# Expert loop of the MoE stage: reordering of scatter, token gather, down product and sigmoid, and the PSUM banks they share

A Trainium2 kernel in raw Bass, reviewed for correctness before it was run.

## The reference

~~~python
import math
import jax, jax.numpy as jnp
from jax import lax
import numpy as np
D_MODEL = 1024
BATCH = 1
SEQ = 256
DEPTH = 1
GRID_W = 64
MEM_LEN = 256
MEM_HEADS = 4
MEM_HEAD_DIM = 128
HEAD_DIM = 64
NA_HEADS = 8
NA_WIN_ROWS = 8
NA_WIN_COLS = 16
DIL_GROUPS = ((128, 1), (512, 4), (2048, 16))
DIL_HEADS_PER_GROUP = 4
DIL_HEADS = DIL_HEADS_PER_GROUP * len(DIL_GROUPS)
DIL_BLOCK = 128
T5_BUCKETS = 32
T5_MAX_DIST = 1024
N_EXPERTS = 32
TOP_K = 4
D_FF = D_MODEL
SWIGLU_ALPHA = 1.702
SWIGLU_LIMIT = 7.0
MOE_BLOCK = 128
RMS_EPS = 1e-6
NEG_INF = -1e30
N_BRANCH = 3
WIDTH_A = NA_HEADS * HEAD_DIM
WIDTH_B = DIL_HEADS * HEAD_DIM
WIDTH_B_OUT = DIL_HEADS_PER_GROUP * HEAD_DIM
WIDTH_C = MEM_HEADS * MEM_HEAD_DIM
IN_COLS = 3 * WIDTH_A + 3 * WIDTH_B + WIDTH_C + N_BRANCH * D_MODEL
kernel_name = "hybrid_gated_na_dilated_mem_moe_encoder"
def rms_norm(x, g):
    xf = x.astype(jnp.float32)
    y = xf * lax.rsqrt(jnp.mean(xf * xf, axis=-1, keepdims=True) + RMS_EPS)
    return (y * g.astype(jnp.float32)).astype(x.dtype)
def neighbourhood_attention(q, k, v, rpb):
    B, S, H, dh = q.shape
    rows = S // GRID_W
    wr = min(NA_WIN_ROWS, rows)
    wc = NA_WIN_COLS
    qg = q.reshape(B, rows, GRID_W, H, dh)
    kg = k.reshape(B, rows, GRID_W, H, dh)
    vg = v.reshape(B, rows, GRID_W, H, dh)
    col = jnp.arange(GRID_W)
    col_start = jnp.clip(col - wc // 2, 0, GRID_W - wc)
    col_idx = col_start[:, None] + jnp.arange(wc)[None, :]
    dc = col_idx - col[:, None]
    scale = dh ** -0.5
    def one_row(r):
        rs = jnp.clip(r - wr // 2, 0, rows - wr)
        k_rows = lax.dynamic_slice_in_dim(kg, rs, wr, axis=1)
        v_rows = lax.dynamic_slice_in_dim(vg, rs, wr, axis=1)
        k_win = k_rows[:, :, col_idx]
        v_win = v_rows[:, :, col_idx]
        q_r = lax.dynamic_index_in_dim(qg, r, axis=1, keepdims=False)
        s = jnp.einsum('bqhd,bnqchd->bhqnc', q_r, k_win).astype(jnp.float32) * scale
        dr = rs + jnp.arange(wr) - r
        bias = rpb[:, dr[None, :, None] + NA_WIN_ROWS - 1, dc[:, None, :] + NA_WIN_COLS - 1]
        s = s + bias[None].astype(jnp.float32)
        p = jax.nn.softmax(s.reshape(B, H, GRID_W, wr * wc), axis=-1)
        p = p.reshape(B, H, GRID_W, wr, wc).astype(v.dtype)
        return jnp.einsum('bhqnc,bnqchd->bqhd', p, v_win)
    out = lax.map(one_row, jnp.arange(rows))
    return out.transpose(1, 0, 2, 3, 4).reshape(B, S, H * dh)
def t5_bucket(rel):
    half = T5_BUCKETS // 2
    max_exact = half // 2
    ret = jnp.where(rel > 0, half, 0)
    n = jnp.abs(rel)
    nf = jnp.maximum(n, 1).astype(jnp.float32)
    large = max_exact + (jnp.log(nf / max_exact) / math.log(T5_MAX_DIST / max_exact)
                         * (half - max_exact)).astype(jnp.int32)
    large = jnp.minimum(large, half - 1)
    return ret + jnp.where(n < max_exact, n, large)
def dilated_group_attention(q, k, v, t5_bias, window, dil):
    B, S, H, dh = q.shape
    half = (window // 2) // dil
    L = S // dil
    def split(t):
        return t.reshape(B, L, dil, H, dh).transpose(0, 2, 1, 3, 4)
    qs, ks, vs = split(q), split(k), split(v)
    nb = -(-L // DIL_BLOCK)
    Lp = nb * DIL_BLOCK
    nk = DIL_BLOCK + 2 * half
    qs = jnp.pad(qs, ((0, 0), (0, 0), (0, Lp - L), (0, 0), (0, 0)))
    kp = jnp.pad(ks, ((0, 0), (0, 0), (half, Lp - L + half), (0, 0), (0, 0)))
    vp = jnp.pad(vs, ((0, 0), (0, 0), (half, Lp - L + half), (0, 0), (0, 0)))
    key_idx = jnp.arange(nb)[:, None] * DIL_BLOCK + jnp.arange(nk)[None, :]
    kb = kp[:, :, key_idx]
    vb = vp[:, :, key_idx]
    qb = qs.reshape(B, dil, nb, DIL_BLOCK, H, dh)
    s = jnp.einsum('brnqhd,brnkhd->brnhqk', qb, kb).astype(jnp.float32) * (dh ** -0.5)
    qi = jnp.arange(nb)[:, None] * DIL_BLOCK + jnp.arange(DIL_BLOCK)[None, :]
    ki = key_idx - half
    rel = ki[:, None, :] - qi[:, :, None]
    valid = (jnp.abs(rel) <= half) & (ki[:, None, :] >= 0) & (ki[:, None, :] < L)
    bias = t5_bias[t5_bucket(rel * dil)].astype(jnp.float32)
    s = s + bias.transpose(0, 3, 1, 2)[None, None]
    s = jnp.where(valid[None, None, :, None], s, NEG_INF)
    lse = jax.nn.logsumexp(s, axis=-1)
    p = jnp.exp(s - lse[..., None]).astype(v.dtype)
    o = jnp.einsum('brnhqk,brnkhd->brnqhd', p, vb)
    o = o.reshape(B, dil, Lp, H, dh)[:, :, :L].transpose(0, 2, 1, 3, 4).reshape(B, S, H, dh)
    lse = lse.transpose(0, 1, 2, 4, 3).reshape(B, dil, Lp, H)[:, :, :L]
    lse = lse.transpose(0, 2, 1, 3).reshape(B, S, H)
    return o, lse
def dilated_mixture(q, k, v, t5_bias):
    B, S, _, dh = q.shape
    G = DIL_HEADS_PER_GROUP
    outs, lses = [], []
    for gi, (window, dil) in enumerate(DIL_GROUPS):
        sl = slice(gi * G, (gi + 1) * G)
        o, l = dilated_group_attention(q[:, :, sl], k[:, :, sl], v[:, :, sl],
                                       t5_bias[:, sl], window, dil)
        outs.append(o)
        lses.append(l)
    w = jax.nn.softmax(jnp.stack(lses, axis=0), axis=0).astype(q.dtype)
    o = jnp.sum(w[..., None] * jnp.stack(outs, axis=0), axis=0)
    return o.reshape(B, S, G * dh)
def memory_attention(q, mk, mv):
    B, S, H, dh = q.shape
    s = jnp.einsum('bshd,bmhd->bhsm', q, mk).astype(jnp.float32) * (dh ** -0.5)
    p = jax.nn.softmax(s, axis=-1).astype(mv.dtype)
    return jnp.einsum('bhsm,bmhd->bshd', p, mv).reshape(B, S, H * dh)
def moe_ffn(h, router_w, router_b, w_gu, b_gu, w_dn, b_dn):
    N, D = h.shape
    logits = (h @ router_w).astype(jnp.float32) + router_b.astype(jnp.float32)
    top_val, top_idx = lax.top_k(logits, TOP_K)
    top_w = jax.nn.softmax(top_val, axis=-1)
    A = N * TOP_K
    e_flat = top_idx.reshape(-1)
    tok_flat = jnp.repeat(jnp.arange(N, dtype=jnp.int32), TOP_K)
    w_flat = top_w.reshape(-1)
    order = jnp.argsort(e_flat)
    e_sorted = e_flat[order]
    counts = jnp.bincount(e_flat, length=N_EXPERTS)
    starts = jnp.cumsum(counts) - counts
    padded = (counts + MOE_BLOCK - 1) // MOE_BLOCK * MOE_BLOCK
    pad_ends = jnp.cumsum(padded)
    pad_starts = pad_ends - padded
    dest = pad_starts[e_sorted] + (jnp.arange(A) - starts[e_sorted])
    n_slots = (-(-A // MOE_BLOCK)) * MOE_BLOCK + N_EXPERTS * MOE_BLOCK
    n_blocks = n_slots // MOE_BLOCK
    slot_tok = jnp.zeros((n_slots,), jnp.int32).at[dest].set(tok_flat[order])
    slot_w = jnp.zeros((n_slots,), h.dtype).at[dest].set(w_flat[order].astype(h.dtype))
    block_expert = jnp.minimum(
        jnp.searchsorted(pad_ends, jnp.arange(n_blocks) * MOE_BLOCK, side='right'), N_EXPERTS - 1)
    xs = h[slot_tok].reshape(n_blocks, MOE_BLOCK, D)
    def expert_block(args):
        xb, e = args
        gu = xb @ w_gu[e] + b_gu[e]
        g = jnp.minimum(gu[:, :D_FF], SWIGLU_LIMIT)
        u = jnp.clip(gu[:, D_FF:], -SWIGLU_LIMIT, SWIGLU_LIMIT)
        a = (u + 1.0) * (g * jax.nn.sigmoid(SWIGLU_ALPHA * g))
        return a @ w_dn[e] + b_dn[e]
    ys = lax.map(expert_block, (xs, block_expert)).reshape(n_slots, D)
    return jnp.zeros_like(h).at[slot_tok].add(ys * slot_w[:, None])
def setup_inputs(seed: int = 0) -> dict:
    key = jax.random.key(seed)
    ks = jax.random.split(key, 24)
    f32 = jnp.float32
    nrm = lambda k, shape, s: jax.random.normal(k, shape, f32) * s
    L = DEPTH
    return {
        "x": nrm(ks[0], (BATCH, SEQ, D_MODEL), 1.0),
        "mem": nrm(ks[1], (BATCH, MEM_LEN, D_MODEL), 1.0),
        "attn_norm_g": 1.0 + nrm(ks[2], (L, D_MODEL), 0.02),
        "mem_norm_g": 1.0 + nrm(ks[3], (L, D_MODEL), 0.02),
        "w_in": nrm(ks[4], (L, D_MODEL, IN_COLS), D_MODEL ** -0.5),
        "w_mem_kv": nrm(ks[5], (L, D_MODEL, 2 * WIDTH_C), D_MODEL ** -0.5),
        "na_rpb": nrm(ks[6], (L, NA_HEADS, 2 * NA_WIN_ROWS - 1, 2 * NA_WIN_COLS - 1), 0.2),
        "t5_rel_bias": nrm(ks[7], (T5_BUCKETS, DIL_HEADS), 0.2),
        "w_branch_a": nrm(ks[8], (L, WIDTH_A, D_MODEL), WIDTH_A ** -0.5),
        "w_branch_b": nrm(ks[9], (L, WIDTH_B_OUT, D_MODEL), WIDTH_B_OUT ** -0.5),
        "w_branch_c": nrm(ks[10], (L, WIDTH_C, D_MODEL), WIDTH_C ** -0.5),
        "w_out": nrm(ks[11], (L, D_MODEL, D_MODEL), D_MODEL ** -0.5),
        "ffn_norm_g": 1.0 + nrm(ks[12], (L, D_MODEL), 0.02),
        "router_w": nrm(ks[13], (L, D_MODEL, N_EXPERTS), D_MODEL ** -0.5),
        "router_b": nrm(ks[14], (L, N_EXPERTS), 0.01),
        "expert_w_gate_up": nrm(ks[15], (L, N_EXPERTS, D_MODEL, 2 * D_FF), D_MODEL ** -0.5),
        "expert_b_gate_up": nrm(ks[16], (L, N_EXPERTS, 2 * D_FF), 0.02),
        "expert_w_down": nrm(ks[17], (L, N_EXPERTS, D_FF, D_MODEL), D_FF ** -0.5),
        "expert_b_down": nrm(ks[18], (L, N_EXPERTS, D_MODEL), 0.02),
        "final_norm_g": 1.0 + nrm(ks[19], (D_MODEL,), 0.02),
    }
def reference(x, mem, attn_norm_g, mem_norm_g, w_in, w_mem_kv, na_rpb, t5_rel_bias,
              w_branch_a, w_branch_b, w_branch_c, w_out, ffn_norm_g, router_w, router_b,
              expert_w_gate_up, expert_b_gate_up, expert_w_down, expert_b_down, final_norm_g):
    B, S, D = x.shape
    M = mem.shape[1]
    split_points = list(np.cumsum([WIDTH_A, WIDTH_A, WIDTH_A, WIDTH_B, WIDTH_B, WIDTH_B, WIDTH_C])[:])
    for l in range(DEPTH):
        h = rms_norm(x, attn_norm_g[l])
        proj = h @ w_in[l]
        qa, ka, va, qb, kb, vb, qc, gate_logits = jnp.split(proj, split_points, axis=-1)
        qa = qa.reshape(B, S, NA_HEADS, HEAD_DIM)
        ka = ka.reshape(B, S, NA_HEADS, HEAD_DIM)
        va = va.reshape(B, S, NA_HEADS, HEAD_DIM)
        qb = qb.reshape(B, S, DIL_HEADS, HEAD_DIM)
        kb = kb.reshape(B, S, DIL_HEADS, HEAD_DIM)
        vb = vb.reshape(B, S, DIL_HEADS, HEAD_DIM)
        qc = qc.reshape(B, S, MEM_HEADS, MEM_HEAD_DIM)
        gates = jax.nn.sigmoid(gate_logits.astype(jnp.float32)).astype(x.dtype)
        gates = gates.reshape(B, S, N_BRANCH, D)
        m = rms_norm(mem, mem_norm_g[l])
        mk, mv = jnp.split(m @ w_mem_kv[l], 2, axis=-1)
        mk = mk.reshape(B, M, MEM_HEADS, MEM_HEAD_DIM)
        mv = mv.reshape(B, M, MEM_HEADS, MEM_HEAD_DIM)
        y_a = neighbourhood_attention(qa, ka, va, na_rpb[l]) @ w_branch_a[l]
        y_b = dilated_mixture(qb, kb, vb, t5_rel_bias) @ w_branch_b[l]
        y_c = memory_attention(qc, mk, mv) @ w_branch_c[l]
        merged = gates[:, :, 0] * y_a + gates[:, :, 1] * y_b + gates[:, :, 2] * y_c
        x = x + merged @ w_out[l]
        h = rms_norm(x, ffn_norm_g[l])
        y = moe_ffn(h.reshape(B * S, D), router_w[l], router_b[l], expert_w_gate_up[l],
                    expert_b_gate_up[l], expert_w_down[l], expert_b_down[l])
        x = x + y.reshape(B, S, D)
    return rms_norm(x, final_norm_g)
_drawn_inputs = setup_inputs
def setup_inputs(seed=0):
    import zlib
    import numpy as np
    out = dict(_drawn_inputs(seed))
    spreads = {}
    factors = {'mem_norm_g': 5.021,
     'expert_b_gate_up': 5.124,
     'expert_b_down': 5.932,
     'final_norm_g': 8.055,
     'na_rpb': 2.867,
     't5_rel_bias': 6.426,
     'router_b': 3.416}
    for name, (base, spread) in spreads.items():
        noise = np.random.default_rng([zlib.crc32(name.encode()), seed]).standard_normal(out[name].shape)
        drawn = base * np.exp(spread * noise) if base else spread * noise
        out[name] = __import__('jax').numpy.asarray(drawn.astype(out[name].dtype))
    for name, factor in factors.items():
        out[name] = (out[name] * factor).astype(out[name].dtype)
    return out
~~~

## The kernel before

This version passed the check below.

Parts that the change does not touch are left out, as marked.

~~~python
import math
from contextlib import ExitStack
import numpy as np
import concourse.bass as bass
from concourse import mybir
F32 = mybir.dt.float32
F32R = mybir.dt.float32r
I32 = mybir.dt.int32
ALU = mybir.AluOpType
ACT = mybir.ActivationFunctionType
AX_X = mybir.AxisListType.X
P = 128
D = 1024
KC = D // P
S = 256
T = S // P
MEM = 256
GRID_W, WIN_COLS, WIN_ROWS = 64, 16, 8
NA_HEADS, HD = 8, 64
DIL = (1, 4, 16)
DIL_WINDOW = (128, 512, 2048)
GROUP_HEADS = 4
DIL_HEADS = GROUP_HEADS * len(DIL)
MEM_HEADS, MEM_HD = 4, 128
T5_BUCKETS, T5_MAX_DIST = 32, 1024
EXPERTS, TOP_K = 32, 4
ALPHA, LIMIT, EPS = 1.702, 7.0, 1e-6
NEG = -1e30
SENTINEL = -3e38
REPLACED = -3.2e38
NO_SLOT = 4096.0
BLK = 64
CHUNK = 2048
RING = 20
ARENA = 47600
MEM_V_SLOT, SCORE_SLOT, GATE_SLOT, QK_SLOT = 7, 8, 10, 17
FRONT_SLOT, FRONT_RING = 12, 4
HIGH_SLOTS = (11, 16)
LATE = {40: 1, 41: 0}
IMAGES = 3
EXPERT_CHUNKS = 12
MAX_OVERFLOW = S * TOP_K // BLK
REL = 2 * S
IMG = 2 * P + 2
SLOTS_W = 256
FRONT = ([("mem", i) for i in range(4)] + [("in", i) for i in (15, 16)] + [("in", i) for i in range(15)]
# ... lines 47 to 50 left out
NF = len(FRONT)
OUT0 = NF - 4
assert tuple(LATE) == (NF - 2, NF - 1)
LAST_A, ONLY_B = FRONT.index(("branch_a", 1)), FRONT.index(("branch_b", 0))
WIDE = (("mem", 2), ("in", 4), ("in", 12), ("in", 17), ("in", 19), ("in", 25))
WIDE_FIRST = [i for i, chunk in enumerate(FRONT) if chunk in WIDE]
WIDE_LAST = [i + 1 for i in WIDE_FIRST]
assert all(FRONT[i + 1] == (FRONT[i][0], FRONT[i][1] + 1) for i in WIDE_FIRST)
PLAIN = [sum(not kind.startswith("branch") for kind, _ in FRONT[:i]) for i in range(NF + 1)]
MERGE_BANK = (6, 7, 2, 3)
OUT_BANK = ((PLAIN[OUT0] % 2, (PLAIN[OUT0] + 1) % 2), (6, 7))
UNITS = [("C", 0, 0), ("C", 1, 0)] + [("A", j, 0) for j in range(4)] + [("B", j, g) for j in range(2) for g in range(3)]
NU = len(UNITS)
OUTPUT_OF = [0, 1, 2, 3, 4, 5, 6, 6, 6, 7, 7, 7]
LAST_OF_B = (8, 11)
SCALE_AT = {4: 2, 5: 3, 6: 4, 7: 5, 8: 6, 11: 7}
TURN_LAG, PV_LAG = 3, 4
WARM = 18
LOW_ON_DVE = 1
STEP_AFTER = {6: 0, 7: 1, 10: 2, 11: 3, 12: 4, 13: 5, 18: 6, 19: 7, 20: 8, 22: 9, 23: 10, 24: 11, 27: 12, 28: 13, 29: 14,
              30: 15}
T5_STORE_AFTER = 11
EARLY_UNITS, EARLY_DIVIDE = 2, 9
STEP_SLOT = {s: i for i, s in STEP_AFTER.items()}
DOWN_BIAS_AT = {10: (0, 0), 11: (0, 1), 12: (1, 0), 13: (1, 1)}
IMAGE_AFTER = {u: 9 if u < 2 + IMAGES else STEP_SLOT[u - IMAGES] + FRONT_RING for u in range(2, NU)}
EARLY_AFTER = {8: (0, 21), 12: (2,), 16: (4,), 20: (6,), 34: (8,), 36: (27,), 38: (17,)}
RAW_LAP = {12: 37, 13: 38}
FIRST_LAP = {10: 39, 14: 40, 16: 40, 18: 40, 19: NF}
FIRST_LONG = 5
LENT_TO = 6
LENT = tuple(EXPERT_CHUNKS * LENT_TO + j for j in (1, 2, 3))
ASIDE = (1, 7)
AHEAD = tuple(RING + c for c in ASIDE)
QK_DONE, QKV_DONE = {"C": 6, "A": 10, "B": 18}, {"C": 6, "A": 12, "B": 21}
QKT = {0: 8, 1: 10, 2: 12, 3: 14, 6: 16, 7: 18, 8: 20, 9: 22, 10: 0, 11: 2, 15: 4, 16: 6}
V_COL = {4: 0, 5: 256, 12: 512, 13: 768, 14: 1024}
Q_SCALE = {0: HD ** -0.5, 1: HD ** -0.5, 6: HD ** -0.5, 7: HD ** -0.5, 8: HD ** -0.5,
           15: MEM_HD ** -0.5, 16: MEM_HD ** -0.5}
GATE_BRANCH = {**{i: (1, i - 17) for i in range(17, 21)}, **{i: (0, i - 25) for i in range(25, 29)},
# ... lines 91 to 103 left out
PART_PAIRS = ((0, 0), (1, 0), (0, 1))
# ... lines 105 to 127 left out
TRANSFERS = transfers()
def last_unit_of(o):
    return max(u for u in range(NU) if OUTPUT_OF[u] == o)
def build(nc, t):
# ... lines 132 to 139 left out
    t5_scratch = nc.dram_tensor("t5_scratch", [DIL_HEADS, REL], F32, kind="Internal").ap()
    with ExitStack() as ctx:
        def sb(name, shape, dt=F32):
            return ctx.enter_context(nc.sbuf_tensor(name, shape, dt))
        def sem(name):
            return ctx.enter_context(nc.semaphore(name))
# ... lines 146 to 222 left out
        XT = nc.alloc_sbuf_tensor_at("gathered_T", [P, 2, KC, 2 * BLK], F32, offset=h_at)
# ... lines 224 to 232 left out
        WT = moe(2, S)
# ... lines 234 to 257 left out
        ps = ctx.enter_context(nc.psum_tensor("ps", [P, 8, 512], F32))
# ... lines 259 to 296 left out
        routed, count_ps, count_in = sem("routed"), sem("count_ps"), sem("count_in")
        P_ready, gathered, XT_ready = sem("P_ready"), sem("gathered"), sem("XT_ready")
        PW_ready, WT_ps, WT_ready = sem("PW_ready"), sem("WT_ps"), sem("WT_ready")
        gate_ready, gu_drained, sig_ready = sem("gate_ready"), sem("gu_drained"), sem("sig_ready")
        prod_ready, act_ready = sem("prod_ready"), sem("act_ready")
        aT_ps, aT_ready, y_ready = sem("aT_ps"), sem("aT_ready"), sem("y_ready")
        sums_done = sem("sums_done")
        final_ready, half_squares, half_mean = sem("final_ready"), sem("half_squares"), sem("half_mean")
# ... lines 305 to 321 left out
        lent_pieces = {LENT[2]: [behind_work[:, 512 * i:512 * (i + 1)] for i in range(4)],
                       LENT[0]: [bias_flat[:, 0:512], bias_flat[:, 512:1024], until_ranked[:], until_routed],
                       LENT[1]: [x_flat[:, 512 * i:512 * (i + 1)] for i in range(4)],
                       ASIDE[1]: [WT.rearrange("p a s -> p (a s)"), up_c, sig, aT.rearrange("p f s -> p (f s)")],
                       ASIDE[0]: [gate_c, *(XT[:, 1, 4 * i:4 * i + 4, :].rearrange("p k s -> p (k s)") for i in range(2)), two_parts]}
        def ring_piece(r, i):
            return ring[:, r, 512 * i:512 * (i + 1)]
        def piece(c, i):
            return lent_pieces[c][i] if c in lent_pieces else ring_piece(ring_slot(c), i)
        LAST_WEIGHTS_BANK = 1
        def fills_through(c):
            return front_fills(ring_slot(c)) + sum(ring_slot(b) == ring_slot(c) for b in TRANSFERS if b <= c and b not in lent_pieces)
        ALL_CHUNKS = EXPERTS * EXPERT_CHUNKS
# ... lines 335 to 356 left out
        def _(sp):
# ... lines 358 to 444 left out
            for c, used in FIRST_LAP.items():
                if used == NF:
# ... lines 447 to 449 left out
                    lend(ASIDE[0], 0, 1, gate_c)
                    lend(ASIDE[0], 1, 2, XT[:, 1].rearrange("p k s -> p (k s)"))
                    lend(ASIDE[0], 3, 1, two_parts)
                    lend(ASIDE[1], 0, 1, lent_pieces[ASIDE[1]][0])
# ... lines 454 to 512 left out
        def _(pe):
# ... lines 514 to 781 left out
            open_with_x(1, 0).then_inc(sums_open, 1)
            def gather_half(half, width, bank=3, ks=range(4)):
                for k in ks:
                    for tt in range(T):
                        last = mm(ps[:, bank, k * P:k * P + width], xn[:, tt, (4 * half + k) * P:(4 * half + k + 1) * P],
                                  P_pair[:, tt, 0:width], tt == 0, tt == T - 1)
                if 3 in ks:
                    last.then_inc(gathered, 1)
            def scatter(wt_slot, by_bank=None):
                for tt in range(T):
                    for hn in range(2):
                        if by_bank and tt + hn:
                            last.then_inc(by_bank, 1)
                        last = mm(ps[:, 4 + 2 * tt + hn, :], WT[64 * hn:64 * hn + 64, wt_slot, tt * P:(tt + 1) * P],
                                  y_sb[64 * hn:64 * hn + 64, :], False, False, skip_group_check=True)
                if by_bank:
                    last.then_inc(by_bank, 1)
            def bias_rows(pick_slot, first=True):
                for b in range(2):
                    mm(ps[:, b, :], pick[:, pick_slot, :], bias_parts[:, b, :], first, False, skip_group_check=True)
            def gate_up(weights, k, xt, first=False):
                for b in range(2):
                    for h in range(2):
                        last = mm(ps[64 * h:64 * h + 64, b, :], xt[:, k, :],
                                  weights(2 * b + h), first, k == KC - 1,
                                  skip_group_check=True)
                last.then_inc(chunk_used, 1)
            def turn_weights(bank=3):
                for tt in range(T):
                    last = nc.tensor.transpose(ps[:, bank, tt * P:(tt + 1) * P], PW[:, tt, :], ident[:])
                last.then_inc(WT_ps, 1)
            def turn_act():
                for f in range(4):
                    last = nc.tensor.transpose(ps[:, 2, f * P:(f + 1) * P], sig.rearrange("p (q f) -> p f q", f=4)[:, f, :], ident[:])
                last.then_inc(aT_ps, 1)
            def down(slot, j, bank):
                for kk in range(2):
                    k = 2 * (j - KC) + kk
                    for hn in range(2):
                        last = mm(ps[64 * hn:64 * hn + 64, bank, :], aT[:, k % 4, BLK * (k // 4):BLK * (k // 4) + BLK],
                                  ring[:, slot, kk * D + 512 * hn:kk * D + 512 * (hn + 1)],
                                  k == 0, k == KC - 1)
                last.then_inc(chunk_used, 1)
            def turn_selected():
                pe.wait_ge(wsel_ready, 1)
                for tt in range(T):
                    nc.tensor.transpose(ps[0:EXPERTS, 3, tt * P:(tt + 1) * P], w_sel[:, tt, :], ident[:]
                                        ).then_inc(wT_ps if tt else WT_ps, 1)
            def add_down_bias(tt, hn):
                pe.wait_ge(b_dn_in, 16)
                mm(ps[:, 4 + 2 * tt + hn, :], wT_sel[:, tt * P:(tt + 1) * P], b_dn[:, 512 * hn:512 * (hn + 1)],
                   False, False, skip_group_check=True)
            pe.wait_ge(P_ready, 1)
            pe.wait_ge(normed, 2)
            pe.wait_ge(tile_normed, 1)
            gather_half(0, 2 * BLK)
            pe.wait_ge(count_in, 1)
            gather_half(1, 2 * BLK, 2, (0, 1))
            def weights_landed(c):
                if c in lent_pieces:
                    pe.wait_ge(lent_in[c], {ASIDE[0]: 48, ASIDE[1]: 32, LENT[0]: 48, LENT[1]: 32, LENT[2]: 16}[c])
                else:
                    pe.wait_ge(landed[ring_slot(c)], 16 * fills_through(c))
            def down_products(n, bank):
                pe.wait_ge(aT_ready, n + 1)
                for j in range(KC, EXPERT_CHUNKS):
                    if n == EXPERTS - 2 and j == KC + 2:
                        pe.wait_ge(gu_drained, EXPERTS + 1)
                        pe.wait_ge(PW_ready, EXPERTS)
                        turn_weights(LAST_WEIGHTS_BANK)
                    c = down_chunk(n) + j - KC
                    if c in TRANSFERS:
                        weights_landed(c)
                    down(ring_slot(c), j, bank)
            for n in range(EXPERTS):
                xt = XT[:, n // 2 % 2, :, BLK * (n % 2):BLK * (n % 2) + BLK]
                if n == 1:
                    pe.wait_ge(P_ready, 2)
                    pe.wait_ge(wT_ok, 1)
                    gather_half(0, 2 * BLK)
                if n:
                    pe.wait_ge(gu_drained, n + 1)
                    pe.wait_ge(pick_ready, n + 1)
                    bias_rows(n % 2)
                if n == 0:
                    pe.wait_ge(XT_ready, 1)
                elif n % 2 == 0:
                    pe.wait_ge(XT_ready, n + 2)
                for k in range(KC):
                    c = gate_up_chunk(n) + k
                    if c in TRANSFERS:
                        weights_landed(c)
                    if n == 0 and k == 4:
                        pe.wait_ge(XT_ready, 2)
                    gate_up(lambda i: piece(c, i), k, xt, n == 0 and k == 0)
                    if n == 0 and k == 2:
                        gather_half(1, 2 * BLK, 2, (2, 3))
                    if n == 0 and k == 3:
                        turn_selected()
                    if k == 3:
                        if n == 0:
                            pe.wait_ge(bias_ready, 1)
                            pe.wait_ge(pick_ready, 1)
                            bias_rows(0, False)
                        if n == 1:
                            pe.wait_ge(act_ready, 1)
                            turn_act()
                        if n >= 2:
                            pe.wait_ge(y_ready, n - 1)
                            scatter((n - 2) % 2)
                        if n in DOWN_BIAS_AT:
                            add_down_bias(*DOWN_BIAS_AT[n])
                        if n >= 1:
                            pe.wait_ge(PW_ready, n)
                            if n == 1:
                                pe.wait_ge(XT_ready, 3)
                            turn_weights()
                    if k == 5 and 1 <= n and n + 2 < EXPERTS:
                        pe.wait_ge(P_ready, n // 2 + 2)
                        pe.wait_ge(WT_ready, n)
                        gather_half(n % 2, 2 * BLK)
                if n >= 1:
                    if n + 2 < EXPERTS:
                        pe.wait_ge(XT_ready, n + 3)
                    else:
                        pe.wait_ge(WT_ready, n)
                    down_products(n - 1, 3)
                    pe.wait_ge(act_ready, n + 1)
                    turn_act()
            pe.wait_ge(y_ready, EXPERTS - 1)
            scatter((EXPERTS - 2) % 2)
            down_products(EXPERTS - 1, 0)
            pe.wait_ge(WT_ready, EXPERTS)
            pe.wait_ge(y_ready, EXPERTS)
            scatter(1, sums_done)
            n_over = pe.value_load(ovf[0:1, MAX_OVERFLOW:MAX_OVERFLOW + 1], min_val=0, max_val=MAX_OVERFLOW)
            with pe.If(0 < n_over):
                with pe.Fori(0, MAX_OVERFLOW) as b:
                    with pe.If(b < n_over):
                        n = b + EXPERTS
                        pe.wait_ge(P_ready, b + (EXPERTS // 2 + 1))
                        for half in range(2):
                            pe.wait_ge(XT_ready, b * 2 + (EXPERTS + half))
                            gather_half(half, BLK)
                        pe.wait_ge(XT_ready, b * 2 + (EXPERTS + 2))
                        pe.wait_ge(pick_ready, b + (EXPERTS + 1))
                        pe.wait_ge(gu_drained, n + 1)
                        bias_rows(1)
                        for k in range(KC):
                            if k % 2 == 0:
                                pe.wait_ge(landed[ring_slot(k)], (b + overflow_fills(k)) * 16)
                            gate_up(lambda i: ring_piece(ring_slot(k), i), k, XT[:, 0, :, 0:BLK])
                            if k == 3:
                                pe.wait_ge(PW_ready, n + 1)
                                turn_weights()
                        pe.wait_ge(WT_ready, n + 1)
                        pe.wait_ge(act_ready, n + 1)
                        turn_act()
                        pe.wait_ge(aT_ready, n + 1)
                        for j in range(KC, EXPERT_CHUNKS):
                            if j % 2 == 0:
                                pe.wait_ge(landed[ring_slot(j)], (b + overflow_fills(j)) * 16)
                            down(ring_slot(j), j, 3)
                        pe.wait_ge(y_ready, n + 1)
                        scatter(1, overflow_added)
        @block.scalar
        def _(act):
            def square_sums(src, junk, m, arrive=None):
                for tt in range(T):
                    if arrive:
                        act.wait_ge(arrive[tt], 16)
                    last = nc.scalar.activation(junk[:, tt, :], src[:, tt, :], ACT.Square, accum_out=sumsq[:, m, tt:tt + 1])
                last.then_inc(sq_done, 1)
                act.wait_ge(sq_done, m)
                nc.scalar.activation(rstd[:, m, :], sumsq[:, m, :], ACT.Sqrt, scale=1.0 / D, bias=eps[:, 0:1]
                                     ).then_inc(std_ready, 1)
            def high_of_turned(parts, turn_no, gain, banks, first=0):
                for q, bank in enumerate(banks, first):
                    act.wait_ge(turned, 4 * turn_no + q + 1)
                    for k in (2 * q, 2 * q + 1):
                        last = nc.scalar.mul(parts[:, 0, k, :], ps[:, bank, (k % 2) * S:(k % 2 + 1) * S],
                                             g_cols[:, gain * KC + k:gain * KC + k + 1])
                    last.then_inc(h_high, 1)
            def high_of_merged(q):
                act.wait_ge(turned, 8 + q + 1)
                nc.scalar.copy(mergedHL[:, q // 2, 0, 2 * (q % 2):2 * (q % 2) + 2, :],
                               ps[:, MERGE_BANK[q], :].rearrange("p (k t) -> p k t", k=2)).then_inc(h_high, 1)
            def high_part(i):
                front_landed(act, i)
                if i >= 2:
                    act.wait_ge(chunk_used, i - 1)
                for h in range(2):
                    half = slice(h * CHUNK // 2, (h + 1) * CHUNK // 2)
                    nc.scalar.copy(high_of(i)[:, half], raw_of(i)[:, half]).then_inc(high_ready, 1)
            act.wait_ge(eps_ready, 1)
            nc.scalar.activation(sumsq[:, 3, 0:1], eps[:], ACT.Sqrt)
            for tt in range(T):
                act.wait_ge(mem_in[tt], 16)
                nc.scalar.activation(mem_n[:, tt, :], mem_raw[:, tt, :], ACT.Square, accum_out=sumsq[:, 0, tt:tt + 1]
                                     ).then_inc(mem_squared, 1)
                act.wait_ge(mem_squared, tt + 1)
                nc.scalar.activation(rstd[:, 0, tt:tt + 1], sumsq[:, 0, tt:tt + 1], ACT.Sqrt, scale=1.0 / D, bias=eps[:, 0:1]
                                     ).then_inc(mem_std, 1)
            act.wait_ge(gcols_ok, 1)
            high_of_turned(mHL, 0, 0, range(4, 8))
            act.wait_ge(high_ready, 2)
            high_part(1)
            act.wait_ge(x_in, 16)
            square_sums(x, xn, 1)
            def exps(u):
                kind, j, g = UNITS[u]
                o = OUTPUT_OF[u]
                act.wait_ge(max_ready, o + 1)
                for hh in range(2):
                    for tt in range(T):
                        p = scores[:, u % 4, hh, tt, 0:P if own_parity(u) else S]
                        last = nc.scalar.activation(p, p, ACT.Exp, bias=neg_max[:, o, 2 * hh + tt:2 * hh + tt + 1],
                                                    accum_out=exp_sum[:, u, 2 * hh + tt:2 * hh + tt + 1])
                last.then_inc(exp_done, 1)
            def divide(u):
                o = OUTPUT_OF[u]
                act.wait_ge(inverse_ready, o + 1)
                for hh in range(2):
# ... lines 1005 to 1044 left out
                            act.wait_ge(branch_evac, 2)
                    src = ps[:, PLAIN[i] % 2, :].rearrange("p (t c) -> p t c", t=2)
                    if kind == "mem":
                        if n < 2:
                            e = nc.scalar.copy(mkT[:, 2 * n:2 * n + 2, :], src)
                        else:
                            e = nc.scalar.copy(mv[:, :, (n - 2) * 256:(n - 1) * 256], src)
                    elif n in Q_SCALE and n < 15:
                        e = nc.scalar.mul(qkT[:, QKT[n]:QKT[n] + 2, :].rearrange("p b (t q) -> p b t q", t=T),
                                          reversed_tiles(src), Q_SCALE[n])
                    elif n in QKT:
                        e = nc.scalar.mul(qkT[:, QKT[n]:QKT[n] + 2, :], src, Q_SCALE.get(n, 1.0))
                    elif n in V_COL:
                        e = nc.scalar.copy(v[:, :, V_COL[n]:V_COL[n] + 256], src)
                    else:
                        buf, c = GATE_BRANCH[n]
                        e = nc.scalar.activation(gate_cols(buf, c * 256, 256), src, ACT.Sigmoid)
                    e.then_inc(front_evac, 1)
                if merging:
                    q = i - ONLY_B - 1
                    high_of_merged(q)
                    high_part(i + 2)
                    if i == OUT0 - 1:
                        high_part(OUT0 + 2)
                        high_of_merged(3)
                        nc.scalar.activation(sumsq[:, 3, 0:1], eps[:], ACT.Sqrt)
                if i in STEP_AFTER:
                    s = STEP_AFTER[i]
                    u = s - TURN_LAG
                    if 0 <= u < NU:
                        act.wait_ge(probs_turned, u + 1)
                        if u >= 2:
                            act.wait_ge(pv_done, u - 1)
                        k = 1 if own_parity(u) else T
                        nc.scalar.copy(pT[:, u % 2, 1, 0:k], ps[:, 7, 0:k * S].rearrange("p (k q) -> p k q", k=k)).then_inc(pT_act, 1)
                    if s < NU and s == last_unit_of(OUTPUT_OF[s]):
                        for w in range(NU):
                            if OUTPUT_OF[w] == OUTPUT_OF[s] and w not in LAST_OF_B:
                                exps(w)
                    u = s - PV_LAG
                    if 0 <= u < NU and u == last_unit_of(OUTPUT_OF[u]):
                        o = OUTPUT_OF[u]
                        act.wait_ge(pv_done, u + 1)
                        high, _, src = output_parts(o)
                        nc.scalar.copy(high, src).then_inc(out_high, 1)
            def squares(tt, half, evacuated):
                act.wait_ge(front_evac, PLAIN[OUT0] + evacuated)
                if tt or half:
                    act.wait_ge(square_parts, 2 * half + tt)
                nc.scalar.activation(ps[:, OUT_BANK[0][0], :], x[:, tt, 512 * half:512 * half + 512], ACT.Square,
                                     accum_out=part_sums[:, tt, half:half + 1]).then_inc(square_parts, 1)
            squares(0, 0, 1)
            squares(1, 0, 2)
            act.wait_ge(x1_turned, 1)
            nc.scalar.copy(x1T[:, 0:2, :], ps[:, 2, :].rearrange("p (k t) -> p k t", k=2)).then_inc(x1T_act, 1)
            squares(0, 1, 3)
            act.wait_ge(x1_turned, 2)
            nc.scalar.copy(x1T[:, 4:8, 0:P], ps[:, 4, :].rearrange("p (k t) -> p k t", k=4))
            act.wait_ge(x1_turned, 3)
            nc.scalar.copy(x1T[:, 4:6, P:2 * P], ps[:, 5, 0:2 * P].rearrange("p (k t) -> p k t", k=2)).then_inc(x1T_act, 1)
            squares(1, 1, 5)
            act.wait_ge(sums_ready, 1)
            nc.scalar.activation(rstd[:, 2, :], sumsq[:, 2, :], ACT.Sqrt, scale=1.0 / D, bias=eps[:, 0:1]).then_inc(std_ready, 1)
            act.wait_ge(rstd_ready, 1)
            act.wait_ge(parts_ps, 1)
            nc.scalar.mul(by_row(xn, 1), rows_of(x, 1), rstd[:, 2, 1:2]).then_inc(tile_normed, 1)
            act.wait_ge(top_ready, 1)
            for tt in range(T):
                last = nc.scalar.activation(prob[:, tt, :], logits[:, tt, 0:EXPERTS], ACT.Exp, bias=neg_top[:, tt:tt + 1])
            last.then_inc(probs_exp, 1)
            act.wait_ge(bias_in, 64)
            nc.scalar.copy(bias_parts[:], bias_raw[:]).then_inc(bias_high, 1)
            def move_gathered(half, xt, width, count_before, bank=3):
                act.wait_ge(gathered, count_before + 1)
                for k in range(4):
                    c = 4 * half + k
                    last = nc.scalar.mul(xt[:, c, 0:width], ps[:, bank, k * P:k * P + width],
                                         g_cols[:, 3 * KC + c:3 * KC + c + 1])
                last.then_inc(XT_ready, 1)
            for half in range(2):
                move_gathered(half, XT[:, 0], 2 * BLK, half, 3 - half)
            def move_weights(n, wt_slot, bank=3):
                act.wait_ge(WT_ps, n + 2)
                nc.scalar.copy(WT[:, wt_slot, :], ps[:, bank, 0:S]).then_inc(WT_ready, 1)
            def sigmoid(n):
                act.wait_ge(gate_ready, n + 1)
                nc.scalar.activation(sig, gate_c, ACT.Sigmoid, scale=ALPHA).then_inc(sig_ready, 1)
            def move_down(chunks, bank, n):
                act.wait_ge(chunk_used, chunks + NF)
                act.wait_ge(prod_ready, n + 1)
                act.wait_ge(sig_ready, n + 1)
                nc.scalar.copy(y_sb, ps[:, bank, :]).then_inc(y_ready, 1)
            for n in range(EXPERTS):
                if n:
                    move_weights(n - 1, (n - 1) % 2)
                if n == 0:
                    sigmoid(n)
                if n + 2 < EXPERTS:
                    move_gathered(n % 2, XT[:, (n // 2 + 1) % 2], 2 * BLK, n + 2)
                if n:
                    sigmoid(n)
                if n == EXPERTS - 1:
                    move_weights(EXPERTS - 1, (EXPERTS - 1) % 2, LAST_WEIGHTS_BANK)
                if n:
                    move_down(down_chunk(n - 1) + 4, 3, n)
            n_over = act.value_load(ovf[0:1, MAX_OVERFLOW:MAX_OVERFLOW + 1], min_val=0, max_val=MAX_OVERFLOW)
            with act.If(0 < n_over):
                with act.Fori(0, MAX_OVERFLOW) as b:
                    with act.If(b < n_over):
                        for half in range(2):
                            move_gathered(half, XT[:, 0], BLK, b * 2 + (EXPERTS + half))
                        move_weights(b + EXPERTS, 1)
                        sigmoid(b + EXPERTS)
                        move_down(b * EXPERT_CHUNKS + (ALL_CHUNKS + EXPERT_CHUNKS), 3, b + EXPERTS)
                        act.wait_ge(overflow_added, b * 4 + 4)
                        nc.scalar.copy(b_tmp[:, 1, 0:1], eps[:])
            nc.scalar.activation(b_tmp[:, 0, 0:1], eps[:], ACT.Sqrt)
            for tt in range(T):
                for h in range(2):
                    cols = slice(512 * h, 512 * h + 512)
                    act.wait_ge(sums_done, 2 * tt + h + 1)
                    if tt and h:
                        act.wait_ge(gained, 1)
                    last = nc.scalar.activation(sig if tt and h else final[:, tt, cols], ps[:, 4 + 2 * tt + h, :], ACT.Square,
                                                accum_out=part_sums[:, tt, h:h + 1])
                    last.then_inc(half_squares, 1)
                act.wait_ge(half_squares, 2 * tt + 2)
                act.wait_ge(half_mean, tt + 1)
                nc.scalar.activation(rstd[:, 3, tt:tt + 1], part_sums[:, tt, 1:2], ACT.Sqrt, scale=1.0 / D,
                                     bias=sumsq[:, 3, tt:tt + 1]).then_inc(std_ready, 1)
            act.wait_ge(rstd_final, 2)
            act.wait_ge(gained, 1)
            nc.scalar.mul(final[:, 1, 512:D], final[:, 1, 512:D], rstd[:, 3, 1:2]).then_inc(act_scaled, 1)
        @block.vector
        def _(dve):
            vec = nc.vector
            links = [0]
            def link(i):
                links[0] += 1
                i.then_inc(dve_chain, 1)
                dve.wait_ge(dve_chain, links[0])
            def normalise(src, dst, m):
                dve.wait_ge(std_ready, m)
                link(vec.reciprocal(rstd[:, m, :], rstd[:, m, :]))
                for tt in range(T):
                    last = vec.tensor_scalar(dst[:, tt, :], src[:, tt, :], rstd[:, m, tt:tt + 1], None, ALU.mult)
                last.then_inc(normed, 1)
            def low_of_turned(parts, turn_no, gain, banks, first=0):
                for q, bank in enumerate(banks, first):
                    dve.wait_ge(h_high, 4 * turn_no + q + 1)
                    high = parts[:, 0, 2 * q:2 * q + 2, :].bitcast(F32)
                    src = ps[:, bank, :].rearrange("p (k t) -> p k t", k=2)
                    for k in range(2):
                        c = gain * KC + 2 * q + k
                        last = vec.scalar_tensor_tensor(parts[:, 1, 2 * q + k, :], src[:, k, :], g_cols[:, c:c + 1],
                                                        high[:, k, :], ALU.mult, ALU.subtract)
                    last.then_inc(h_low, 1)
            def low_of_merged(q):
                dve.wait_ge(h_high, 8 + q + 1)
                ks = slice(2 * (q % 2), 2 * (q % 2) + 2)
                vec.tensor_tensor(mergedHL[:, q // 2, 1, ks, :], ps[:, MERGE_BANK[q], :].rearrange("p (k t) -> p k t", k=2),
                                  mergedHL[:, q // 2, 0, ks, :].bitcast(F32), ALU.subtract).then_inc(h_low, 1)
            def merge(y, gate_buf, lo, width, add):
                m, g = xn[:, :, lo:lo + width], gate_cols(gate_buf, lo, width)
                if not add:
                    return vec.tensor_tensor(m, g, y, ALU.mult)
                link(vec.tensor_tensor(g, g, y, ALU.mult))
                return vec.tensor_tensor(m, m, g, ALU.add)
            vec.memset(eps[:], EPS).then_inc(eps_ready, 1)
            vec.memset(ones, 1.0).then_inc(ones_ready, 1)
            for tt in range(T):
                dve.wait_ge(mem_std, tt + 1)
                link(vec.reciprocal(rstd[:, 0, tt:tt + 1], rstd[:, 0, tt:tt + 1]))
                vec.tensor_scalar(mem_n[:, tt, :], mem_raw[:, tt, :], rstd[:, 0, tt:tt + 1], None, ALU.mult).then_inc(mem_normed, 1)
            dve.wait_ge(gcols_ps, 1)
            vec.tensor_copy(g_cols[:], ps[:, 3, 0:4 * KC]).then_inc(gcols_ok, 1)
            for h in range(2):
                if h:
                    front_landed(dve, 0)
                else:
                    dve.wait_ge(first_half_in, 16)
                half = slice(h * CHUNK // 2, (h + 1) * CHUNK // 2)
                vec.tensor_copy(high_of(0)[:, half], raw_of(0)[:, half]).then_inc(high_ready, 1)
            dve.wait_ge(gcols_ok, 1)
            low_of_turned(mHL, 0, 0, range(4, 8))
            dve.wait_ge(high_ready, 2 * LOW_ON_DVE + 2)
            front_landed(dve, LOW_ON_DVE)
            half = slice(CHUNK // 2, CHUNK)
            vec.tensor_tensor(low_of(LOW_ON_DVE)[:, half], raw_of(LOW_ON_DVE)[:, half], high_of(LOW_ON_DVE)[:, half].bitcast(F32),
                              ALU.subtract).then_inc(low_by_dve, 1)
            normalise(x, xn, 1)
            low_of_turned(hHL, 1, 1, range(4, 8))
            dve.wait_ge(t5_ps, 1)
            vec.tensor_copy(t5_rows, ps[0:DIL_HEADS, 7, :]).then_inc(t5_copied, 1)
            for i, (kind, n) in enumerate(FRONT):
# ... lines 1240 to 1376 left out
            keys_at[1] = slice(1, 2)
            gather_matrix(BLK, BLK, iota[:, 0:BLK]).then_inc(P_ready, 1)
            dve.wait_ge(count_ps, 1)
            vec.tensor_copy(count, ps[:, 2, 0:EXPERTS]).then_inc(count_in, 1)
# ... lines 1381 to 1411 left out
            def expert(n, key_tile, slots, e, chunks, pick_next=None):
# ... lines 1413 to 1428 left out
                dve.wait_ge(aT_ps, n + 1)
                vec.tensor_copy(aT, ps[:, 2, :].rearrange("p (f s) -> p f s", f=4)).then_inc(aT_ready, 1)
            for n in range(EXPERTS):
                if n % 2 == 0 and n + 2 < EXPERTS:
                    dve.wait_ge(gathered, n + 2)
                    for a in range(2):
                        keys_at[1] = slice(n + 2 + a, n + 3 + a)
                        last = gather_matrix(BLK * a, BLK, iota[:, 0:BLK])
                    last.then_inc(P_ready, 1)
                expert(n, keys, iota[:, 0:BLK], slice(n, n + 1), NF + gate_up_chunk(n) + KC,
                       (n + 1) % 2 if n + 1 < EXPERTS else None)
            dve.wait_ge(chunk_used, ALL_CHUNKS + NF)
            vec.tensor_copy(y_sb, ps[:, 0, :]).then_inc(y_ready, 1)
            dve.wait_ge(routed, 1)
            n_over = dve.value_load(ovf[0:1, MAX_OVERFLOW:MAX_OVERFLOW + 1], min_val=0, max_val=MAX_OVERFLOW)
            with dve.If(0 < n_over):
                dve.wait_ge(iota_in, 32)
                with dve.Fori(0, MAX_OVERFLOW) as b:
                    with dve.If(b < n_over):
# ... lines 1448 to 1450 left out
                        keys_at[0], keys_at[1] = okeys, bass.ds(e_b, 1)
                        gather_matrix(0, BLK, slots).then_inc(P_ready, 1)
                        pick_rows(1, bass.ds(e_b, 1))
                        expert(b + EXPERTS, okeys, slots, bass.ds(e_b, 1),
# ... lines 1455 to 1480 left out
def constants():
# ... lines 1482 to 1499 left out
    return {"pick": pick.reshape(P, 2, EXPERTS + 1), "bucket_onehot": onehot, "group_of_head": group, "na_mask": na_mask, "ident": np.eye(P, dtype=np.float32),
            "stack4": np.tile(np.eye(EXPERTS, dtype=np.float32), (4, 1)),
            "earlier": np.triu(np.ones((P, P), np.float32), 1), "iota": np.arange(D, dtype=np.float32)}
_DIRECT = ["x", "mem", "w_in", "w_mem_kv", "t5_rel_bias", "w_branch_a", "w_branch_b", "w_branch_c", "w_out", "router_w",
           "router_b", "expert_w_gate_up", "expert_b_gate_up", "expert_w_down", "expert_b_down", "final_norm_g"]
def kernel(**inputs):
# ... lines 1506 to 1519 left out
    t = {n: nc.dram_tensor(f"in_{n}", a.shape, mybir.dt.from_np(a.dtype), kind="ExternalInput").ap()
         for n, a in arrays.items()}
    t["out"] = nc.dram_tensor("out_0", (1, S, D), F32, kind="ExternalOutput").ap()
# ... lines 1523 to 1526 left out
~~~

## The change

The change shortens the chain of waits in the steady state of the expert loop. From expert 2 on, the gather for a coming pair moves from PSUM bank 3 to bank 2, after the gate/up products, so its evacuation can overlap the down products that use bank 3. The scatter of expert n-2 moves from chunk 3 to chunk 6, giving ScalarE more time to produce `y_sb`. ScalarE runs the sigmoid before evacuating the gather, so the activation is ready sooner.

~~~diff
--- before.py
+++ after.py
@@ -885,28 +885,34 @@
                             bias_rows(0, False)
                         if n == 1:
                             pe.wait_ge(act_ready, 1)
                             turn_act()
-                        if n >= 2:
-                            pe.wait_ge(y_ready, n - 1)
-                            scatter((n - 2) % 2)
                         if n in DOWN_BIAS_AT:
                             add_down_bias(*DOWN_BIAS_AT[n])
                         if n >= 1:
                             pe.wait_ge(PW_ready, n)
                             if n == 1:
                                 pe.wait_ge(XT_ready, 3)
                             turn_weights()
-                    if k == 5 and 1 <= n and n + 2 < EXPERTS:
-                        pe.wait_ge(P_ready, n // 2 + 2)
-                        pe.wait_ge(WT_ready, n)
-                        gather_half(n % 2, 2 * BLK)
+                    if k == 5 and n == 1:
+                        pe.wait_ge(P_ready, 2)
+                        pe.wait_ge(WT_ready, 1)
+                        gather_half(1, 2 * BLK)
+                    if k == 6 and n >= 2:
+                        pe.wait_ge(y_ready, n - 1)
+                        scatter((n - 2) % 2)
+                if 2 <= n and n + 2 < EXPERTS:
+                    pe.wait_ge(P_ready, n // 2 + 2)
+                    pe.wait_ge(aT_ready, n)
+                    gather_half(n % 2, 2 * BLK, 2)
                 if n >= 1:
-                    if n + 2 < EXPERTS:
-                        pe.wait_ge(XT_ready, n + 3)
+                    if n == 1:
+                        pe.wait_ge(XT_ready, 4)
                     else:
                         pe.wait_ge(WT_ready, n)
                     down_products(n - 1, 3)
+                    if 2 <= n and n + 2 < EXPERTS:
+                        pe.wait_ge(XT_ready, n + 3)
                     pe.wait_ge(act_ready, n + 1)
                     turn_act()
             pe.wait_ge(y_ready, EXPERTS - 1)
             scatter((EXPERTS - 2) % 2)
@@ -1136,13 +1142,13 @@
                 nc.scalar.copy(y_sb, ps[:, bank, :]).then_inc(y_ready, 1)
             for n in range(EXPERTS):
                 if n:
                     move_weights(n - 1, (n - 1) % 2)
-                if n == 0:
+                if n != 1:
                     sigmoid(n)
                 if n + 2 < EXPERTS:
-                    move_gathered(n % 2, XT[:, (n // 2 + 1) % 2], 2 * BLK, n + 2)
-                if n:
+                    move_gathered(n % 2, XT[:, (n // 2 + 1) % 2], 2 * BLK, n + 2, 3 if n < 2 else 2)
+                if n == 1:
                     sigmoid(n)
                 if n == EXPERTS - 1:
                     move_weights(EXPERTS - 1, (EXPERTS - 1) % 2, LAST_WEIGHTS_BANK)
                 if n:
~~~

## The check

The check is the build for the chip, then a run in the instruction-level simulator with its race detector on. The run must end, and the outputs must be finite and agree with the reference within bounds. The ways it can end:

A. it passes
B. a data race: two accesses to the same memory (SBUF, PSUM or DRAM) that nothing orders, a PSUM bank conflict among them
C. a semaphore race: a wait that different increments can meet, or an increment or clear that is not ordered with a wait and can change what the wait sees
D. deadlock or hang: instructions wait on each other for ever, whether the build finds the cycle, the simulator stops, or the run times out
E. NaN or inf turns up in an output or on the way
F. wrong values: finite, but they differ from the reference by more than the check allows
G. a read of memory that was never written or still holds another tile's data, or an access out of bounds
H. the build refuses the kernel: no space, an operand or instruction that the hardware rules do not allow, or a check of the builder such as low-precision accumulation
I. the chip stops the program with an error

## The review, before the run

**Bank 3, from trip 2 on (least trusted).** In trip n, three things touch it:
- PE `turn_weights()` writes columns 0..255 after `k == 3`.
- ACT `move_weights(n - 1, ...)` reads them.
- `down_products(n - 1, 3)` overwrites the whole bank, and ACT `move_down(..., 3, n)` copies it with `nc.scalar.copy(y_sb, ps[:, bank, :]).then_inc(y_ready, 1)`.

Transposed weights before the down product are ordered by `pe.wait_ge(WT_ready, n)`.

The other direction is the question: the copy of trip n-1 must finish before `turn_weights()` of trip n. Before the change, `pe.wait_ge(y_ready, n - 1)` stood just above `turn_weights()` at `k == 3`. It belonged to the scatter, but it also freed bank 3. Now that wait is at `k == 6`, after the transposes.

With n = 2: in trip 1 PE runs `down_products(0, 3)`, and ACT's `move_down(..., 3, 1)` reads bank 3 and raises `y_ready` to 1. Before writing bank 3 in trip 2, PE waits on:
- `act_ready` 2, `gu_drained` 3, `pick_ready` 3 and `PW_ready` 2, apparently all VectorE progress in expert 1;
- `XT_ready` 4, which ACT raises before `move_down` in its trip 1;
- weight landings.

None of these follows the copy. ACT's next instruction after it is `move_weights(1, 1)`, which waits for `WT_ps` 3, raised by the very transpose in question. So `y_ready` alone can carry the order.

A hidden wait on `y_ready` inside VectorE's `expert` could close this, but nothing visible needs one. Reuse of `y_sb` already appears covered by the `chunk_used` threshold. In time, the copy probably ends during the four gate/up chunks, so values would come out right. That is timing, not order. PE write against ACT read in one bank is also the collision that the Trainium skill's PSUM page describes.

**Bank 2.** The gather waits `pe.wait_ge(aT_ready, n)`, so VectorE has copied the activation of expert n-1. ACT reads the gather and raises `XT_ready` to n+3. PE waits for that value before `turn_act()`. Safe. For n = 30 and 31 there is no gather, and `down_products` waits `aT_ready`. Safe.

**Gather counts.** `gathered` is 2 after trip 0, 4 after trip 1, and n+3 after trip n for 2 ≤ n < 30. ACT waits `count_before + 1` = n+3. VectorE waits n+2 on even n. `P_ready` is n//2+2. All agree.

**XT.** ACT writes slot `(n // 2 + 1) % 2` while PE reads `n // 2 % 2`. PE has waited `XT_ready` n+2 before an even trip. Safe.

**WT slots.** Scatter in trip n reads slot `(n-2)%2`. ACT may write `(n-1)%2` at the same time. The next write of the read slot needs a `WT_ps` that PE raises after this scatter: from trip n+1 or, for n = 31, from `down_products` of the same trip. Safe.

**y_sb.** Scatter at `k == 6` precedes the `chunk_used` increment of chunk 7, so anything that VectorE drains after expert n's gate/up follows it. ACT's next `move_down` waits for later down chunks. Safe.

**sig.** `sigmoid(n)` waits `gate_ready` n+1, which VectorE raises after `aT_ps` n, so the previous `turn_act` has read `sig`. Safe.

**Deadlock.** ACT runs `move_weights`, `sigmoid`, `move_gathered`, `move_down`. PE supplies `WT_ps` at `k == 3`, gate/up by `k == 7`, then the gather, then the down products. PE's wait at `k == 6` needs only ACT trip n-1. No cycle. Trip 1 keeps its old order on both engines.

**Numerics and build.** Shapes and start flags are unchanged. Only the order of additions into banks 4 to 7 moves. `gather_half` in bank 2 was already used in trip 0.

**Chances.** A 0.11, B 0.83, C 0.01, D 0.02, E 0.005, F 0.015, G 0.005, H 0.005, I 0.00.

Forecast: B

## The result

The version failed with a data race.

~~~text
PsumBankConflict: PSUM bank conflict (core 0): PE WRITE(ps) and the earlier Activation READ(ps) both use PSUM bank 3, partitions 0-31, and nothing orders them: the earlier instruction is Activation instruction #292 and engine PE is only synchronized with Activation instructions through #291. Two engines may not access one 2048-byte PSUM bank within the same 32-partition quadrant at the same time, reads included and whether or not their bytes overlap (here partitions 0-127 on Activation and 0-127 on PE): the bank is one single-ported RAM per partition and the hardware does not arbitrate. On trn2 the NEFF runs to completion and NRT reports TRAINIUM_NC_ERROR_TYPE_PSUM_COLLISION (NRT_EXEC_COMPLETED_WITH_ERR, code 1004), a colliding read can return corrupted data and a colliding Activation or DVE write is mostly dropped; measured for every pairing of a PE write, an Activation read or write and a DVE read or write in one block, clean across quadrants and across banks. Order the two with a semaphore wait, or put them on different banks. (neuron-cc's scheduler fences such pairs, in a pass concourse does not run; Tile serializes the accesses to each PSUM bank.)
Prior Instruction I-6287 : ACT TensorCopy wait:S[sig_ready]>=2 out=[dt.float32@arena_49_set+41984:[[47600, 128], [1, 512]]] in=[dt.float32@ps_set+1536:[[4096, 128], [1, 512]]]  update:S[y_ready]++1
Current Instruction I-3126 :  PE Matmult wait:S[PW_ready]>=2 out=[dt.float32@ps_set+1536:[[4096, 128], [1, 128]]] in=[dt.float32@ident_set:[[128, 128], [1, 128]], dt.float32@arena_49_set+41216:[[47600, 128], [1, 128]]] start_tensor_calc=True stop_tensor_calc=True is_transpose=True tile_size=(128, 128) tile_position=(0, 0) 
~~~

## The repair

A later version passed the same check. Against the failing version:

~~~diff
--- before.py
+++ after.py
@@ -886,25 +886,26 @@
                         if n == 1:
                             pe.wait_ge(act_ready, 1)
                             turn_act()
                         if n in DOWN_BIAS_AT:
                             add_down_bias(*DOWN_BIAS_AT[n])
                         if n >= 1:
                             pe.wait_ge(PW_ready, n)
                             if n == 1:
                                 pe.wait_ge(XT_ready, 3)
+                            else:
+                                pe.wait_ge(y_ready, n - 1)
                             turn_weights()
                     if k == 5 and n == 1:
                         pe.wait_ge(P_ready, 2)
                         pe.wait_ge(WT_ready, 1)
                         gather_half(1, 2 * BLK)
                     if k == 6 and n >= 2:
-                        pe.wait_ge(y_ready, n - 1)
                         scatter((n - 2) % 2)
                 if 2 <= n and n + 2 < EXPERTS:
                     pe.wait_ge(P_ready, n // 2 + 2)
                     pe.wait_ge(aT_ready, n)
                     gather_half(n % 2, 2 * BLK, 2)
                 if n >= 1:
                     if n == 1:
                         pe.wait_ge(XT_ready, 4)
                     else:
~~~

## Which parts matter

Each of these was run through the same check:

- only the part of the repair at lines 895 to 895 (from `turn_weights()`) of the failing version: passed the check
- only the part of the repair at lines 901 to 901 (from `pe.wait_ge(y_ready, n - 1)`) of the failing version: failed with a data race, as before

## Why

The fault is the move of one wait. Before the change, at `k == 3`, `pe.wait_ge(y_ready, n - 1)` stood above `turn_weights()`. It was written next to `scatter((n - 2) % 2)`, but it served two ends: it told PE that `y_sb` was filled, and that ScalarE had finished reading PSUM bank 3. The change carried the wait to `k == 6` together with the scatter and left `turn_weights()` at `k == 3`.

Bank 3 has these users around the boundary between two trips:

- In trip n-1, `down_products(n - 2, 3)` on PE fills the bank.
- ScalarE's `move_down(..., 3, n - 1)` copies all 512 columns with `nc.scalar.copy(y_sb, ps[:, bank, :]).then_inc(y_ready, 1)`.
- In trip n, PE's `turn_weights()` writes columns 0 to 255 of the same bank.

The tool's message fits n = 2. The PE instruction waits for `S[PW_ready]>=2`, and the code waits `pe.wait_ge(PW_ready, n)`. It writes 128 columns at `ps_set+1536`; 1536 is 3 times 512, so this is bank 3 and the first transpose. The ScalarE copy waits for `S[sig_ready]>=2`. `move_down` waits `n + 1`, so it belongs to trip 1, and it raises `y_ready` from 0 to 1.

None of PE's visible waits before that transpose stands for this copy. `XT_ready` at 4 is raised by `move_gathered` in ScalarE's trip 1, which comes before `move_down`. `act_ready`, `gu_drained`, `pick_ready` and `PW_ready` are not raised by this copy. ScalarE's next work after the copy is `move_weights(1, 1)`. That needs `WT_ps` at 3, which this transpose group itself raises, so it can order nothing earlier. The tool says as much: the copy is Activation instruction #292, and PE is synchronized only through #291.

Trip 1 has no such hazard, because ScalarE runs no `move_down` in trip 0. Later trips repeat the pattern of trip 2, though the tool printed only the first conflict.

The repair adds `else: pe.wait_ge(y_ready, n - 1)` directly before `turn_weights()`. For n = 2 this waits for 1, the increment attached to the copy named in the message, so the copy has completed before the first transpose is issued. That part alone passed the check. It is a cure: it supplies the missing order in every trip from 2 on.

The other part deletes the wait at `k == 6`. Alone it failed with the same race. With the new wait in place it only drops a duplicate, because PE has already seen that value earlier in its own program order.

The gather's move to bank 2 and the new sigmoid order are kept unchanged in the passing version, so they are not the fault. The runs do not show which ScalarE instruction #291 is, nor whether the changed schedule gains time once the wait is back at `k == 3`.

## On a chip

It can do harm on a chip: the Trainium skill's PSUM page says that a PE write against a ScalarE read in one bank and quadrant raises `PSUM_COLLISION` and can corrupt the read, and here the transpose also overwrites columns that the copy reads. The collision needs the two to overlap in time; a transpose that ran wholly before the copy would hand it wrong values without one. PE runs bias rows and four gate/up chunks in between, so the copy would probably be finished, but that is a judgement from the code and no chip run is shown.

## The review in hindsight

The review was right, and the deciding step was to ask what the moved wait had done besides serving the scatter: "It belonged to the scatter, but it also freed bank 3." It then listed the remaining PE waits before the transposes of trip 2, all but the weight landings with their values, and found that none follows the copy. It also saw that ScalarE's next instruction waits on the transpose itself, so only `y_ready` could carry the order. The tool named the same two accesses, in the same trips.

Its one reservation, a hidden wait on `y_ready` inside VectorE's `expert`, was fair, since those lines are left out; the result shows that no such path orders the pair. It kept the likely timing apart from the missing order, and so did not let plausible values turn the forecast towards a pass.

## What to carry to other kernels

When a wait moves along with the instruction it was written for, list every later instruction on that engine that was also relying on it, above all writes into a PSUM bank that another engine reads. For each such write, find the increment attached to the last read on each other engine and check that the writer has waited for that value, or for one that follows it, before it writes. Distance in the instruction stream is not order. If two instructions on one engine need the same value of a semaphore, keep the wait before the earlier one; the later copy of it is then redundant where no branch skips the first and nothing clears the semaphore in between.
